# A change to a kernel

A Trainium2 kernel in Tile. Each change is traced through the code before it is run; then its result is given, and at the end why.

## The inputs

From the reference program:

~~~python
D_MODEL = 2048
BATCH = 1
SEQ = 128
DEPTH = 1
DEC_BATCH = 1
DEC_SEQ = 256
PAST_LEN = 128
GRID_W = 64
MLSTM_WIDTH = D_MODEL // 2
N_HEADS = 8
HEAD_DIM = MLSTM_WIDTH // N_HEADS
POOL_WIDTH = D_MODEL - MLSTM_WIDTH
POOL_WINDOWS = (2, 4, 8, 16)
N_POOL_GROUPS = len(POOL_WINDOWS)
POOL_GROUP_DIM = POOL_WIDTH // N_POOL_GROUPS
N_GATES = 4
PROJ_WIDTH = 4 * MLSTM_WIDTH + N_GATES * N_HEADS + POOL_WIDTH
D_FF = 4 * D_MODEL
CHUNK = 128
N_MOD = 6
EPS = 1e-6
kernel_name = "hymba_mlstm_pool_flow_step"
_drawn_inputs = setup_inputs
def setup_inputs(seed: int = 0) -> dict:
    key = jax.random.key(seed)
    ks = jax.random.split(key, 20)
    nrm = jax.random.normal
    f32 = jnp.float32
    x_prompt = nrm(ks[0], (BATCH, SEQ, D_MODEL), f32)
    x_sample = nrm(ks[1], (DEC_BATCH, DEC_SEQ, D_MODEL), f32)
    c = nrm(ks[2], (DEC_BATCH, D_MODEL), f32)
    state_C = 0.5 * nrm(ks[3], (DEC_BATCH, DEPTH, 2, N_HEADS, HEAD_DIM, HEAD_DIM), f32)
    state_n = 0.5 * nrm(ks[4], (DEC_BATCH, DEPTH, 2, N_HEADS, HEAD_DIM), f32)
    state_m = 0.5 * nrm(ks[5], (DEC_BATCH, DEPTH, 2, N_HEADS), f32)
    c_ctx = nrm(ks[6], (D_MODEL,), f32)
    w_in = nrm(ks[7], (DEPTH, D_MODEL, PROJ_WIDTH), f32) * D_MODEL ** -0.5
    ib = 0.1 * nrm(ks[8], (DEPTH, 2, N_HEADS), f32)
    fb = jnp.linspace(3.0, 6.0, N_HEADS, dtype=f32) + 0.1 * nrm(ks[9], (DEPTH, 2, N_HEADS), f32)
    gate_bias = jnp.stack([ib[:, 0], fb[:, 0], ib[:, 1], fb[:, 1]], axis=1)
    mlstm_norm_w = 1.0 + 0.1 * nrm(ks[10], (DEPTH, MLSTM_WIDTH), f32)
    pool_w = nrm(ks[11], (DEPTH, N_POOL_GROUPS, POOL_GROUP_DIM, POOL_GROUP_DIM), f32) * POOL_GROUP_DIM ** -0.5
    pool_scale = 1.0 + 0.1 * nrm(ks[12], (DEPTH, POOL_WIDTH), f32)
    w_out = nrm(ks[13], (DEPTH, MLSTM_WIDTH + POOL_WIDTH, D_MODEL), f32) * (MLSTM_WIDTH + POOL_WIDTH) ** -0.5
    ada_w = nrm(ks[14], (DEPTH, D_MODEL, N_MOD * D_MODEL), f32) * (0.5 * D_MODEL ** -0.5)
    ada_b = 0.02 * nrm(ks[15], (DEPTH, N_MOD * D_MODEL), f32)
    norm_w = 1.0 + 0.1 * nrm(ks[16], (DEPTH, 4, D_MODEL), f32)
    w1 = nrm(ks[17], (DEPTH, D_MODEL, D_FF), f32) * D_MODEL ** -0.5
    w2 = nrm(ks[18], (DEPTH, D_FF, D_MODEL), f32) * D_FF ** -0.5
    return {"x_prompt": x_prompt, "x_sample": x_sample, "c": c,
            "state_C": state_C, "state_n": state_n, "state_m": state_m,
            "c_ctx": c_ctx, "w_in": w_in, "gate_bias": gate_bias, "mlstm_norm_w": mlstm_norm_w,
            "pool_w": pool_w, "pool_scale": pool_scale, "w_out": w_out,
            "ada_w": ada_w, "ada_b": ada_b, "norm_w": norm_w, "w1": w1, "w2": w2}
def setup_inputs(seed=0):
    import zlib
    import numpy as np
    out = dict(_drawn_inputs(seed))
    spreads = {}
    factors = {'state_C': 5.431, 'state_n': 8.0, 'state_m': 8.0, 'mlstm_norm_w': 3.875}
    for name, (base, spread) in spreads.items():
        noise = np.random.default_rng([zlib.crc32(name.encode()), seed]).standard_normal(out[name].shape)
        drawn = base * np.exp(spread * noise) if base else spread * noise
        out[name] = __import__('jax').numpy.asarray(drawn.astype(out[name].dtype))
    for name, factor in factors.items():
        out[name] = (out[name] * factor).astype(out[name].dtype)
    return out
~~~

## The kernel

This version passes the check below. Parts that the changes do not touch are left out, as marked.

~~~python
from contextlib import ExitStack
import concourse.bass as bass
import concourse.tile as tile
from concourse import mybir
from concourse._compat import with_exitstack
F32 = mybir.dt.float32
F32R = mybir.dt.float32r
AF = mybir.ActivationFunctionType
ALU = mybir.AluOpType
AX = mybir.AxisListType
P = 128
D = 2048
KT = D // P
NTOK = 384
NH = 8
M = 1024
DFF = 8192
EPS = 1e-6
WINDOWS = (2, 4, 8, 16)
GROUPS = ((0, 128), (128, 384))
C_ID, C_ONE, C_SEL, C_U, C_NU, C_L, C_NL, C_PC, C_PL = 0, 1, 2, 3, 4, 5, 6, 7, 11
N_CST = 15
N_SLOT = 56
N_W = 4
N_ADA = 4
# ... lines 26 to 32 stand in the diff
def hymba_kernel(
    ctx: ExitStack,
    tc: tile.TileContext,
    x_prompt, x_sample, c, state_C, state_n, state_m, c_ctx, w_in, gate_bias, mlstm_norm_w,
    pool_w, pool_scale, w_out, ada_w, ada_b, norm_w, w1, w2, consts,
    y_prompt, y_sample, new_C, new_n, new_m,
):
    nc = tc.nc
    w_in, w_out, w1, w2, ada_w = w_in[0], w_out[0], w1[0], w2[0], ada_w[0]
# ... lines 42 to 54 stand in the diff
    cc = const.tile([P, 2, 16], F32, name="cc")
    vp_scope, pre_scope = ExitStack(), ExitStack()
# ... lines 57 to 62 stand in the diff
    vsb = [vp.tile([P, NH, 129], F32, name=f"v{i}") for i in range(3)]
    gsb = vp.tile([P, 3, 32], F32, name="gsb")
    x_tok = [pre.tile([P, D], F32, tag=f"x{i}", name=f"xtok{i}") for i in range(3)]
    for t, src in zip(x_tok, (x_prompt[0], x_sample[0, 0:128], x_sample[0, 128:256])):
        nc.sync.dma_start(t, src)
    nc.scalar.dma_start(prm[0:96, 1, :], ada_b[0].rearrange("(r p) -> r p", p=P))
    nc.scalar.dma_start(prm[0:64, 0, :], norm_w[0].rearrange("i (k p) -> (i k) p", p=P))
    nc.scalar.dma_start(prm[64:72, 0, :], mlstm_norm_w[0].rearrange("(k p) -> k p", p=P))
    nc.scalar.dma_start(prm[72:80, 0, :], pool_scale[0].rearrange("(k p) -> k p", p=P))
    gbias = const.tile([P, 32], F32, name="gbias")
    nc.gpsimd.dma_start(gbias, gate_bias[0].rearrange("g h -> (g h)").partition_broadcast(P))
    mprev = const.tile([40, 3], F32, name="mprev")
    nc.vector.memset(mprev, 0.0)
    for d in range(2):
        nc.gpsimd.dma_start(mprev[32 * d:32 * d + 8, 1 + d:2 + d], state_m[0, 0, d, :].unsqueeze(1))
    mhalf = const.tile([P, 8], F32, name="mhalf")
    nc.vector.memset(mhalf, -0.5)
    order = ExitStack()
    order.enter_context(tc.manual_schedule(engines={mybir.EngineType.PE, mybir.EngineType.DVE, mybir.EngineType.Activation}))
    cT = const.tile([P, 16, 38], F32, name="cT")
    nc.vector.memset(cT, 0.0)
    sg = const.tile([P, 2, 16], F32, name="sg")
# ... lines 85 to 94 left out
    def load_w(pieces, name, n=1024, after=(), later=None):
        raw = wp.tile([P, 1024], F32, tag="raw", name=f"raw_{name}", bufs=3)
        a = pieces[0][1].shape[1]
        rv = raw[:, 0:n].rearrange("p (a b) -> p a b", a=a)
        for off, src in pieces:
            load_w.ins = nc.sync.dma_start(rv[:, :, off:off + src.shape[2]], src).ins
        hi = wp.tile([P, 1024], F32R, tag="hi", name=f"hi_{name}", bufs=N_W)
        lo = wp.tile([P, 1024], F32R, tag="lo", name=f"lo_{name}", bufs=N_W)
# ... lines 103 to 113 left out
        nc.tensor.matmul(ps, lh, rh, start=start, stop=False)
        nc.tensor.matmul(ps, lh, rl, start=False, stop=False)
# ... lines 116 to 118 left out
    class Feed:
        def __init__(self, gen, rate):
            self.gen, self.rate, self.due = gen, rate, 0.0
        def __call__(self):
            self.due += self.rate
            while self.due >= 1.0:
                self.due -= 1.0
                next(self.gen, None)
        def finish(self):
            for _ in self.gen:
                pass
    def gemm_T(w, cols, xs, n, evac, feeds=(), korder=(0, 1, 2, 3), name="g", hold=None):
        wv = wview(w)
        acc = {}
        for g, c0 in enumerate(cols):
            for o in range(2):
                acc[g, o] = bank(f"acc_{name}_{c0}_{o}")
        for ki, kc in enumerate(korder):
            for g, c0 in enumerate(cols):
                hi, lo = load_w([(0, wv[:, 4 * kc:4 * kc + 4, c0:c0 + 256])], f"{name}_{c0}_{kc}", after=hold(ki, g) if hold else ())
                for k in range(4):
                    xh, xl = xs(4 * kc + k)
                    for o in range(2):
                        mm3(acc[g, o][:, 0:n], hi[:, k, o * P:(o + 1) * P], lo[:, k, o * P:(o + 1) * P],
                            xh[:, 0:n], xl[:, 0:n], ki == 0 and k == 0, ki == 3 and k == 3)
                for f in feeds:
                    f()
        for g, c0 in enumerate(cols):
            for o in range(2):
                evac(c0 // P + o, acc[g, o])
    def split_T(src, name, n=NTOK):
        hi, lo = slot(f"{name}h", F32R), slot(f"{name}l", F32R)
        nc.scalar.activation(hi[:, 0:n], src, AF.Copy)
        nc.vector.tensor_tensor(lo[:, 0:n], src, hi[:, 0:n].bitcast(F32), op=ALU.subtract)
        return hi, lo
    def rstd_cols(out, ss, n, scale):
        nc.vector.tensor_scalar(out, ss, scale, EPS, op0=ALU.mult, op1=ALU.add)
        nc.gpsimd.tensor_tensor(out, out, mhalf[:, 0:n], op=ALU.pow)
    def bcast_row(col, name, ps=None):
        dg = slot(f"dg_{name}")
        dgv = dg[:, 0:NTOK].rearrange("p (i t) -> p i t", t=P)
        nc.vector.tensor_tensor(dgv, ident.unsqueeze(1).to_broadcast([P, 3, P]), col.unsqueeze(2).to_broadcast([P, 3, P]), op=ALU.mult)
        ps = bank(f"bc_{name}") if ps is None else ps
        nc.tensor.matmul(ps[:, 0:NTOK], ones, dg[:, 0:NTOK], start=True, stop=True)
        return ps
    mod = const.tile([P, 6, KT, 2], F32, name="mod")
    aw = ada_w.rearrange("(p j) n -> p j n", j=16)
    def ada_mat(parts, tags=("ada",), raws=None):
        n, nk = len(parts), parts[0][2]
        w, nj = nk * P, 8 // nk
        ps = bank(f"ada_{parts[0][0]}_{parts[0][1]}")
        for b, (i, k0, _) in enumerate(parts):
            c0 = i * D + k0 * P
            for j0 in range(0, 16, nj):
                tag = tags[b % len(tags)]
# ... lines 174 to 180 stand in the diff
                    g = j % 4
                    nc.tensor.matmul(ps[32 * g:32 * g + 32, 0:w], cT[:, j, 6 - 2 * b:38 - 2 * b], raw[:, a, :],
# ... lines 183 to 189 stand in the diff
            nc.tensor.matmul(ps[:, 256 + 8 * k:256 + 8 * k + 2 * n], sb[:, k * P:(k + 1) * P], cst[:, C_SEL, 0:2 * n], start=True, stop=True)
        for b, (i, k0, _) in enumerate(parts):
            ada_finish(i, k0, nk, ps[:, 256:256 + 8 * nk].rearrange("p (k r) -> p k r", r=8)[:, :, 2 * b:2 * b + 2])
        yield
    def ada_finish(i, k0, nk, ps):
        v = mod[:, i, k0:k0 + nk, :]
        nc.vector.tensor_tensor(
            v, ps,
            abias[:, i, k0:k0 + nk].unsqueeze(2).to_broadcast([P, nk, 2]), op=ALU.add)
        if i in (1, 4):
            w = nw[:, i // 2, k0:k0 + nk].unsqueeze(2).to_broadcast([P, nk, 2])
            nc.vector.scalar_tensor_tensor(v, v, 1.0, w, op0=ALU.add, op1=ALU.mult)
        elif i in (2, 5):
            w = nw[:, 1 if i == 2 else 3, k0:k0 + nk].unsqueeze(2).to_broadcast([P, nk, 2])
            nc.vector.tensor_tensor(v, v, w, op=ALU.mult)
    def ada_vec(i, c, n, pool):
# ... lines 206 to 212 stand in the diff
        yield
        for t in range(16 // nj):
            ahead = load(t + 1) if t < 16 // nj - 1 else None
            for a in range(nj):
                for g in range(2):
                    cj = sg[:, g, nj * t + a:nj * t + a + 1]
                    if t == 0 and a == 0:
                        nc.vector.tensor_scalar(acc[:, g, :], raw[:, a, :], cj, None, op0=ALU.mult)
                    else:
                        nc.vector.scalar_tensor_tensor(acc[:, g, :], raw[:, a, :], cj, acc[:, g, :], op0=ALU.mult, op1=ALU.add)
            raw = ahead
            if ahead is not None:
                yield
        yield
        w = n // 2
        nk = w // P
        ps = bank(f"adav_{i}_{c}")
        for h in range(2):
# ... lines 231 to 237 stand in the diff
        for k in range(nk):
            nc.tensor.matmul(pf[:, 4 * k:4 + 4 * k], sb[:, k * P:(k + 1) * P], ident[:, 0:P:32], start=True, stop=True)
        for h in range(2):
            ada_finish(i, c // P + nk * h, nk, pf[:, 0:4 * nk].rearrange("p (k r) -> p k r", r=4)[:, :, 2 * h:2 * h + 2])
        yield
    ksteps = [(k, 2) for k in range(0, KT, 2)]
    NS = len(ksteps)
    def first_ada():
        for k0, nk in ksteps:
            yield from ada_mat([(0, k0, nk), (1, k0, nk)], ("ada", "lo") if k0 == 0 else ("ada",))
    ada0 = first_ada()
    pp = bank("pp")
# ... lines 250 to 252 left out
    nc.vector.tensor_copy(prmT[:, 0:80], pp[:, 96:176])
    ssq = const.tile([P, 3, 2], F32, name="ssq")
    junk = wp.tile([P, 1024], F32, tag="hi", name="junk", bufs=N_W)
    rx = const.tile([P, 3], F32, name="rx")
    for i in (0, 1, 2):
        for q in range(2):
# ... lines 259 to 265 stand in the diff
    def transpose_x(k):
        ps = bank(f"xt_{k}")
        for i in range(3):
            nc.tensor.transpose(ps[:, i * P:(i + 1) * P], x_tok[i][:, k * P:(k + 1) * P], ident)
        t = slot(f"xT{k}")
        if k % 2:
            nc.scalar.activation(t[:, 0:NTOK], ps[:, 0:NTOK], AF.Copy)
        else:
            nc.vector.tensor_copy(t[:, 0:NTOK], ps[:, 0:NTOK])
        xT.append(t)
    for op in X_ORDER:
        if op == "t":
            transpose_x(len(xT))
        elif op == "a":
            next(ada0)
        else:
            nc.vector.tensor_copy(rbc, bcast_row(rx, "rx")[:, 0:NTOK])
# ... lines 283 to 285 left out
    u_sb = [pre.tile([P, M], F32, tag=f"x{i}", name=f"u{i}") for i in range(3)]
# ... lines 287 to 289 left out
    def make_h(s, between=None):
        ts = []
        for k in range(ksteps[s][0], sum(ksteps[s])):
            t, hi, lo = slot(f"hm{k}"), slot(f"hh{k}", F32R), slot(f"hl{k}", F32R)
# ... lines 294 to 296 left out
        for n, (k, t, hi, lo) in enumerate(ts):
# ... lines 298 to 302 left out
            h.append((hi, lo))
        return i1.ins, i2.ins
    def load_chunk(s, ci, after=(), later=None):
        kind, c0, w = chunks[ci]
        ks = slice(ksteps[s][0], sum(ksteps[s]))
        if kind == "u":
            n, pieces = w, [(0, wv_in[:, ks, U0 + c0:U0 + c0 + w])]
        else:
            n, pieces = w * P, [(0, wv_in[:, ks, V0 + c0 * P:V0 + (c0 + w) * P])]
            if c0 == 6:
                pieces.append((n, wv_in[:, ks, 4 * M:4 * M + 32]))
                n += 32
        return load_w(pieces, f"{kind}_{c0}_{s}", ksteps[s][1] * n, after, later) + (n,)
# ... lines 316 to 319 left out
    order.close()
    for k in range(len(xT), KT):
        transpose_x(k)
    for s in range(NS):
        for ci, (kind, c0, w) in enumerate(chunks):
            k0, nk = ksteps[s]
# ... lines 326 to 332 stand in the diff
                for i in range(3):
                    sl = slice(i * P, (i + 1) * P)
                    nc.tensor.matmul(acc[i][:, 0:n], xh[:, sl], hi[:, k, :], start=k == 0, stop=False)
                    nc.tensor.matmul(acc[i][:, 0:n], xh[:, sl], lo[:, k, :], start=False, stop=False)
                    nc.tensor.matmul(acc[i][:, 0:n], xl[:, sl], hi[:, k, :], start=False, stop=k == nk - 1)
            for _ in range(ADA_STEPS[ci]):
# ... lines 339 to 341 left out
            for i in range(3):
                if kind == "u":
                    dst, src = u_sb[i][:, c0:c0 + w], acc[i][:, 0:n]
                else:
                    dst, src = vsb[i][:, c0:c0 + w, 0:128], acc[i][:, 0:w * P].rearrange("p (h e) -> p h e", e=P)
                if s == 0:
                    nc.scalar.activation(dst, src, AF.Copy)
                else:
                    nc.vector.tensor_tensor(dst, src, dst, op=ALU.add)
                if kind == "v" and c0 == 6:
                    nc.vector.tensor_tensor(gsb[:, i, :], acc[i][:, w * P:n], gbias if s == 0 else gsb[:, i, :], op=ALU.add)
    hx = lambda k: h[k]
    mix = [None] * KT
    def pooling():
        for gi in range(4):
            ph = []
            for ct in range(2):
# ... lines 359 to 365 stand in the diff
            for dt_ in range(2):
                ps = bank(f"poolo_{gi}_{dt_}")
                for ct in range(2):
                    s = slice(dt_ * P, (dt_ + 1) * P)
                    mm3(ps[:, 0:NTOK], hi[:, ct, s], lo[:, ct, s], ph[ct][0][:, 0:NTOK], ph[ct][1][:, 0:NTOK], ct == 0, ct == 1)
                ch = 2 * gi + dt_
                t = slot(f"mixp{ch}")
                nc.scalar.activation(t[:, 0:NTOK], ps[:, 0:NTOK], AF.Copy, scale=psc[:, ch:ch + 1])
                mix[8 + ch] = t
            yield
    tokc = ((0, 1, 2), (0, 2, 1))
    last = (127, 0)
    acol = vp.tile([P, 3, 2, 8], F32, name="acol")
    ecol = vp.tile([P, 3, 8, 2], F32, name="ecol")
    gcol = vp.tile([P, 3, 2, 8], F32, name="gcol")
    glast = vp.tile([P, 40], F32, name="glast")
    nT = vp.tile([P, 16], F32, name="nT")
    mrow = vp.tile([104, 3, P], F32R, name="mrow")
    pick = vp.tile([104, 40], F32R, name="pick")
    def gates():
        lf = vp.tile([P, 3, 2, 8], F32, name="lf")
        lt = vp.tile([P, 3, 2, 8], F32, name="lt")
# ... lines 388 to 396 left out
        for i in range(3):
            nc.vector.scalar_tensor_tensor(lf[:, i], fg[:, i], 0.0, lt[:, i], op0=ALU.min, op1=ALU.subtract)
# ... lines 399 to 401 left out
        nc.vector.scalar_tensor_tensor(pick, ident[0:104, 0:40], -1.0, ident[0:104, 64:104], op0=ALU.mult, op1=ALU.subtract)
        yield
        ps_a, ps_b = bank("ps_a"), bank("ps_b")
        tri = ((C_U, C_NU), (C_L, C_NL))
        for i in range(3):
            cols = slice(i * P, (i + 1) * P)
            for part in range(3):
                for d in range(2):
                    r = slice(32 * d, 32 * d + 8)
# ... lines 411 to 419 stand in the diff
            nc.scalar.activation(bS[r], ps_b[r, 0:NTOK].rearrange("p (i t) -> p i t", t=P), AF.Copy)
        mnew = vp.tile([40, 1], F32, name="mnew")
        for s in range(3):
            for d in range(2):
                r, i = slice(32 * d, 32 * d + 8), tokc[d][s]
                src = aS[r, i, :] if d == 0 else aS[r, i, ::-1]
                dst = mS[r, i, :] if d == 0 else mS[r, i, ::-1]
                nc.vector.tensor_tensor_scan(dst, src, src, mprev[r, i:i + 1], op0=ALU.max, op1=ALU.max)
                if s < 2:
                    out = mnew[r] if s == 0 else mprev[r, tokc[d][2]:tokc[d][2] + 1]
                    nc.vector.tensor_tensor(out, bS[r, i, last[d]:last[d] + 1], mS[r, i, last[d]:last[d] + 1], op=ALU.add)
                    if s == 0:
                        nc.gpsimd.dma_start(new_m[0, 0, d, :].unsqueeze(1), mnew[r])
        nc.scalar.activation(mrow, mS, AF.Copy)
        for d in range(2):
            r = slice(32 * d, 32 * d + 8)
            nc.vector.tensor_tensor(mrow[64 + 32 * d:72 + 32 * d], mS[r], mrow[r].bitcast(F32), op=ALU.subtract)
        for i in (1, 2):
            nc.scalar.activation(gS[0:40, i, :], mS[0:40, i, :], AF.Exp, scale=-1.0, bias=mprev[:, i:i + 1])
        nc.vector.tensor_tensor(bS[0:40], bS[0:40], mS[0:40], op=ALU.add)
        nc.scalar.activation(bS[0:40], bS[0:40], AF.Exp, scale=-1.0)
        gd = vp.tile([40, 40], F32, name="gd")
        for d, cols in ((0, slice(0, 32)), (1, slice(32, 40))):
            nc.vector.tensor_scalar(gd[:, cols], ident[0:40, cols], gS[0:40, 1 + d, last[d]:last[d] + 1], None, op0=ALU.mult)
        yield
        for src, dst in ((aS, acol), (bS, ecol), (gS, gcol)):
# ... lines 446 to 453 left out
        ps = bank("ps_n0")
# ... lines 455 to 472 left out
    def attention(hp):
# ... lines 474 to 481 left out
        ws4 = att.tile([P, 4, 2], F32, tag="ws", name=f"ws_{hp}")
# ... lines 483 to 508 left out
        def weighted(i, d, sp):
            ws = ws4[:, steps.index((i, d))]
# ... lines 511 to 526 left out
        def outputs(i):
            hs = att.tile([P, 2, P], F32, tag="hs", name=f"hs_{hp}_{i}", bufs=3)
# ... lines 529 to 612 left out
    att = att_scope.enter_context(tc.tile_pool(name="att", bufs=2))
# ... lines 614 to 634 left out
    ps = bank("ps_nout")
# ... lines 636 to 644 left out
    def accumulate_sq(src, acc, first, name):
        if first:
            nc.scalar.activation(acc[:, 0:NTOK], src, AF.Square)
        else:
            t = slot(f"sq_{name}")
            nc.scalar.activation(t[:, 0:NTOK], src, AF.Square)
            nc.gpsimd.tensor_tensor(acc[:, 0:NTOK], acc[:, 0:NTOK], t[:, 0:NTOK], op=ALU.add)
    def evac_mo(t, ps):
        if t < KT - 2:
            accumulate_sq(ps[:, 0:NTOK], sqa, t == 0, f"mo{t}")
        else:
            sqs.append(slot(f"sq_mo{t}"))
            with tc.high_priority():
                nc.scalar.activation(sqs[-1][:, 0:NTOK], ps[:, 0:NTOK], AF.Square)
        mo[t] = ps
        for u in ((t,) if t < KT - 2 else () if t == KT - 2 else (KT - 2, KT - 1)):
            m = slot(f"mo{u}")
            nc.scalar.activation(m[:, 0:NTOK], mo[u][:, 0:NTOK], AF.Copy)
            mo[u] = m
    for cols in ([0, 256], [512], [768], [1024], [1280], [1536], [1792]):
        gemm_T(w_out, cols, lambda k: mixs[k], NTOK, evac_mo, (ada1, ada2), korder=(2, 3, 0, 1), name="wo")
    ada1.finish()
# ... lines 667 to 672 stand in the diff
        for n, acc in enumerate(accs):
            for i in range(3):
                token_rstd_rows.ins = nc.tensor.matmul(
                    ps[:, 496 + 3 * n + i:497 + 3 * n + i], acc[:, i * P:(i + 1) * P], ones[:, 0:1], start=True, stop=True).ins
        r = const.tile([P, 3], F32, name=f"r_{name}")
        if na == 1:
            rstd_cols(r, ps[:, 496:499], 3, 1.0 / D)
        else:
            nc.vector.tensor_reduce(r, ps[:, 496:496 + 3 * na].rearrange("p (n i) -> p i n", i=3), axis=AX.X, op=ALU.add)
            rstd_cols(r, r, 3, 1.0 / D)
        if between is not None:
            between()
        return bcast_row(r, name, ps)
    mlp = ctx.enter_context(tc.tile_pool(name="mlp", bufs=2))
    gf_dram = dram.tile([32, P], F32, name="gf_dram")
    def norm_h2():
        for k, (hi, lo) in enumerate(h2):
            t = mlp.tile([P, NTOK], F32, tag="z", name=f"h2n{k}")
            nc.vector.tensor_tensor(t, hi[:, 0:NTOK].bitcast(F32), lo[:, 0:NTOK].bitcast(F32), op=ALU.add)
            nc.vector.tensor_tensor(t, t, r2bc, op=ALU.mult)
            for g, (a, b) in enumerate(GROUPS):
                sh = mod[:, 3, k, g:g + 1]
                nc.scalar.activation(hi[:, a:b], t[:, a:b], AF.Identity, bias=sh)
                nc.vector.scalar_tensor_tensor(lo[:, a:b], t[:, a:b], sh, hi[:, a:b].bitcast(F32), op0=ALU.add, op1=ALU.subtract)
            yield
    def evac_normed(t, ps):
        z = mlp.tile([P, NTOK], F32, tag="z", name=f"z{t}")
# ... lines 700 to 712 stand in the diff
        yield
    xr = []
# ... lines 715 to 720 stand in the diff
            for _ in range(4):
                next(gfg)
    with tc.manual_schedule(engines={mybir.EngineType.PE}):
        r1bc = token_rstd_rows([sqa, sqs[0], sqs[1]], "r1", fill)
        fill()
    sqb = slot("sqb")
# ... lines 727 to 729 left out
    def make_h2(k):
        if k < KT - N_X:
            hi, lo = slot(f"h2h{k}", F32R), slot(f"h2l{k}", F32R)
        else:
            hi, lo = (mlp.tile([P, 386], F32R, name=f"h2{c}{k}", bufs=1) for c in "hl")
        m = mo[k]
        for g, (a, b) in enumerate(GROUPS):
            nc.vector.scalar_tensor_tensor(m[:, a:b], m[:, a:b], mod[:, 2, k, g:g + 1], r1bc[:, a:b], op0=ALU.mult, op1=ALU.mult)
        nc.vector.tensor_tensor(m[:, 0:NTOK], xr[k][:, 0:NTOK], m[:, 0:NTOK], op=ALU.add)
        for g, (a, b) in enumerate(GROUPS):
            sc = mod[:, 4, k, g:g + 1]
            i1 = nc.scalar.activation(hi[:, a:b], m[:, a:b], AF.Copy, scale=sc)
            i2 = nc.vector.scalar_tensor_tensor(lo[:, a:b], m[:, a:b], sc, hi[:, a:b].bitcast(F32), op0=ALU.mult, op1=ALU.subtract)
        make_h2.ins = i1.ins, i2.ins
        nc.scalar.activation(hi[:, 384:386], mod[:, 3, k, :], AF.Copy)
        nc.vector.tensor_tensor(lo[:, 384:386], mod[:, 3, k, :], hi[:, 384:386].bitcast(F32), op=ALU.subtract)
        h2.append((hi, lo))
    def hx2(k):
# ... lines 748 to 750 left out
    def square_x1(k, eng):
        if k == 0:
            nc.scalar.activation(sqb[:, 0:NTOK], mo[k][:, 0:NTOK], AF.Square)
            return
        t = slot(f"sq_x1{k}")
        nc.scalar.activation(t[:, 0:NTOK], mo[k][:, 0:NTOK], AF.Square)
# ... lines 757 to 763 stand in the diff
                nc.gpsimd.dma_start(x1_blk[:, :, c0:c0 + 32], t[32 * b:32 * b + 32, :].rearrange("p (s c) -> p s c", c=32))
            mo[k] = None
            yield
    hid = {}
    r2bc = const.tile([P, NTOK], F32, name="r2bc")
    def evac_hid(t, ps):
        z = mlp.tile([P, NTOK], F32, tag="z", name=f"z{t}")
        bz = mlp.tile([P, 2], F32, tag="bz", name=f"bz{t}")
        nc.vector.tensor_copy(bz, ps[:, 384:386])
        nc.vector.tensor_tensor(z, ps[:, 0:NTOK], r2bc, op=ALU.mult)
        for g, (a, b) in enumerate(GROUPS):
            nc.scalar.activation(z[:, a:b], z[:, a:b], AF.Relu, bias=bz[:, g:g + 1])
        nc.vector.tensor_tensor(z, z, z, op=ALU.mult)
        hid[t] = split_T(z, f"hid{t}")
    w2v = wview(w2)
    def mlp_mm(acc, k, t, xh, xl, hi, lo, ch):
        s = slice(t * P, (t + 1) * P)
        nc.tensor.matmul(acc, xh[:, s], hi, start=k == 8 * ch, stop=False)
        nc.tensor.matmul(acc, xh[:, s], lo, start=False, stop=False)
        nc.tensor.matmul(acc, xl[:, s], hi, start=False, stop=k == 8 * ch + 7)
    def mlp_out(ch, feeds=(), done=None):
        for n in range(4):
            ws = []
            acc = [bank(f"y_{ch}_{n}_{i}") for i in range(3)] if done is None or n < 3 else None
            for k0 in range(8 * ch, 8 * ch + 8, 2):
                w = load_w([(0, w2v[:, k0:k0 + 2, n * 512:(n + 1) * 512])], f"w2_{k0}_{n}")
                ws.append(w)
                if done is None or n < 3:
                    for k in range(2):
                        for i in range(3):
                            mlp_mm(acc[i], k0 + k, i, *hid[k0 + k], w[0][:, k, :], w[1][:, k, :], ch)
                for f in feeds:
                    f()
            if done is not None and n == 3:
                return ws
            for i in range(3):
                dst = y[i][:, n * 512:(n + 1) * 512]
                if ch == 0:
                    nc.vector.tensor_copy(dst, acc[i])
                else:
                    nc.vector.tensor_tensor(dst, acc[i], dst, op=ALU.add)
                if done is not None:
                    done(i, n * 512, n * 512 + 512)
    grp = lambda n: n * 256
    late = []
    def first_side():
        for n in range(3):
            if n == 0:
                with tc.issue_after(mm3.ins):
                    next(gfg)
            yield
            for k in range(4 * n, 4 * n + 4):
                square_x1(k, nc.gpsimd)
            yield
            yield
        for k in range(12, 16):
            square_x1(k, nc.vector)
        yield
        late.append(nc.vector.tensor_copy(r2bc, token_rstd_rows([sqb], "r2")[:, 0:NTOK]).ins)
        yield
        yield
        yield from store_x1()
    def gate_late():
        while True:
            with tc.issue_after(late[0]):
# ... lines 829 to 844 stand in the diff
                gf[g, hf] = t
        for i in range(3):
            for a, b in pieces:
                x1t[i, a] = slot(f"x1t{i}_{a}")
                nc.gpsimd.dma_start(x1t[i, a][:, 0:b - a], x1_dram[i].rearrange("q t c -> (q t) c")[:, a:b])
# ... lines 850 to 856 stand in the diff
        nc.vector.tensor_tensor(y[i][:, a:b], y[i][:, a:b], gf[min(i, 1), a // 1024][:, a % 1024:a % 1024 + b - a], op=ALU.mult)
    def norm_y(i, n):
        r = ry[:, i:i + 1]
        nc.vector.tensor_reduce(r, ssy[:, i, 0:n], axis=AX.X, op=ALU.add)
        rstd_cols(r, r, 1, 1.0 / D)
    def residual(i):
        dst = y_prompt[0] if i == 0 else y_sample[0, (i - 1) * P:i * P]
        for n, (a, b) in enumerate(pieces):
            nc.vector.scalar_tensor_tensor(y[i][:, a:b], y[i][:, a:b], ry[:, i:i + 1], x1t[i, a][:, 0:b - a], op0=ALU.mult, op1=ALU.add)
            (nc.sync if n % 2 else nc.scalar).dma_start(dst[:, a:b], y[i][:, a:b])
            yield
    def last_part(ws):
        side = iter(())
        for i, a, b in ((0, 0, 512), (1, 0, 512), (2, 0, 256), (2, 256, 512)):
            acc = bank(f"y_7_3_{i}_{a}")
            for k in range(8):
                w = ws[k // 2]
                mlp_mm(acc[:, 0:b - a], 56 + k, i, *hid[56 + k], w[0][:, k % 2, a:b], w[1][:, k % 2, a:b], 7)
            dst = y[i][:, 1536 + a:1536 + b]
            nc.vector.tensor_tensor(dst, acc[:, 0:b - a], dst, op=ALU.add)
            done(i, 1536 + a, 1536 + b, side if a else iter(()))
# ... lines 878 to 880 left out
            else:
                norm_y(i, 5 if i == 2 else 4)
                for _ in side:
                    pass
                side = residual(i)
                if i == 0:
                    for _ in side:
# ... lines 888 to 908 stand in the diff
    import numpy as np
    f = np.float32
    i = np.arange(P)
    le = (i[:, None] <= i[None, :]).astype(f)
    ge = (i[:, None] >= i[None, :]).astype(f)
    s = np.zeros((P, P), f)
# ... lines 915 to 918 left out
    for row in (128, 64):
        for w in WINDOWS:
            m = np.zeros((P, P), f)
            for t in range(P):
                r0 = t // row * row
                lo, hi = max(t - w // 2, r0), min(t + w // 2, r0 + row)
                m[lo:hi, t] = 1.0 / (hi - lo)
                m[t, t] -= 1.0
            mats.append(m)
    return np.concatenate(mats, axis=1)
_INS = ['x_prompt', 'x_sample', 'c', 'state_C', 'state_n', 'state_m', 'c_ctx', 'w_in', 'gate_bias', 'mlstm_norm_w',
        'pool_w', 'pool_scale', 'w_out', 'ada_w', 'ada_b', 'norm_w', 'w1', 'w2', 'consts']
_OUTS = [((1, 128, 2048), 'float32'), ((1, 256, 2048), 'float32'), ((1, 1, 2, 8, 128, 128), 'float32'),
         ((1, 1, 2, 8, 128), 'float32'), ((1, 1, 2, 8), 'float32')]
def kernel(**inputs):
# ... lines 934 to 941 left out
    for name in _INS:
        a = _np.ascontiguousarray(inputs[name])
        arrays[f"in_{name}_dram"] = a
        args.append(nc.dram_tensor(f"in_{name}_dram", a.shape, _mybir.dt.from_np(a.dtype), kind="ExternalInput").ap())
    for i, (shape, dtype) in enumerate(_OUTS):
        dt = _mybir.dt.from_np(_np.dtype(dtype))
        args.append(nc.dram_tensor(f"out_{i}_dram", shape, dt, kind="ExternalOutput").ap())
# ... lines 949 to 952 left out
~~~

## The check

Each version is built for the chip and then run in the instruction-level simulator with its race detector on. The run must end, and the outputs must be finite and agree with the reference within bounds. A version can fail by a data race, a semaphore race, a deadlock, NaN or inf, wrong values, a read of memory that it has not written, or a refusal by the build. The simulator fills memory that was never written with NaN and refuses most reads of bytes that still belong to an earlier tile. Tile gives a tile its slot at its first write; tiles of one tag take their slots in the order in which the code first writes them, while other ready work may be reordered; a deadlock over slots is found when the kernel is built.

## Change 1, to the kernel above

~~~diff
--- before.py
+++ after.py
@@ -26,7 +26,9 @@
 N_E = 1
 ADA_STEPS = (4, 0, 5, 0, 0)
 X_ORDER = "tatatatabtatatatat"
-N_X = 2
+N_X = 4
+RATE_GF = 0.65
+S_FIRST, S_LAST = 2, 6
 RATES = (1.5, 1.3, 1.3)
 RATE_MAT = 0.35
 @with_exitstack
@@ -42,13 +44,15 @@
     const = ctx.enter_context(tc.tile_pool(name="const", bufs=1))
     wp = ctx.enter_context(tc.tile_pool(name="wp", bufs=3))
     slots = ctx.enter_context(tc.tile_pool(name="slots", bufs=N_SLOT))
+    ada_scope = ExitStack()
+    adap = [ada_scope.enter_context(tc.tile_pool(name="adap", bufs=1))]
     psum = ctx.enter_context(tc.tile_pool(name="psum", bufs=8, space=bass.MemoryType.PSUM))
     dram = ctx.enter_context(tc.tile_pool(name="dram", bufs=1, space=bass.MemoryType.DRAM))
     def slot(name, dt=F32):
         return slots.tile([P, 386], dt, tag="t", name=name)
     def bank(name):
         return psum.tile([P, 512], F32, tag="ps", name=name)
-    cst = const.tile([P, N_CST, P], F32, name="cst")
+    cst = const.tile([P, 3, P], F32, name="cst")
     cs_src = consts.rearrange("p (n q) -> p n q", q=P)
     ident = cst[:, C_ID, :]
     ones = cst[:, C_ONE, :]
@@ -57,6 +61,7 @@
     vp = vp_scope.enter_context(tc.tile_pool(name="vp", bufs=1))
     pre = pre_scope.enter_context(tc.tile_pool(name="pre", bufs=1))
     prm = pre.tile([P, 2, P], F32, name="prm")
+    masks = vp.tile([P, N_CST - 3, P], F32, name="masks")
     nc.sync.dma_start(cc[:, 0, :], c_ctx.rearrange("(p j) -> p j", j=16))
     nc.scalar.dma_start(cc[:, 1, :], c[0].rearrange("(p j) -> p j", j=16))
     nc.sync.dma_start(cst[:, 0:3], cs_src[:, 0:3])
@@ -174,7 +179,7 @@
                 if raws and tag is None:
                     raw = raws.pop(0).rearrange("p (j c) -> p j c", c=w)
                 else:
-                    raw = wp.tile([P, nj, w], F32, tag=tag, name=f"ada_raw_{i}_{k0}_{j0}", bufs=N_W if tag == "lo" else N_ADA)
+                    raw = (wp if tag == "lo" else adap[0]).tile([P, nj, w], F32, tag=tag, name=f"ada_raw_{i}_{k0}_{j0}", bufs=N_W if tag == "lo" else N_ADA)
                 nc.sync.dma_start(raw, aw[:, j0:j0 + nj, c0:c0 + w])
                 for a in range(nj):
                     j = j0 + a
@@ -183,7 +188,7 @@
                                      start=b == 0 and j < 4, stop=b == n - 1 and j >= 12)
                 if b < n - 1 or j0 + nj < 16:
                     yield
-        sb = wp.tile([P, 512], F32, tag="adasb", name=f"ada_sb_{parts[0][0]}_{parts[0][1]}", bufs=1)
+        sb = adap[0].tile([P, 512], F32, tag="adasb", name=f"ada_sb_{parts[0][0]}_{parts[0][1]}", bufs=1)
         nc.scalar.activation(sb[:, 0:w], ps[:, 0:w], AF.Copy)
         yield
         for k in range(nk):
@@ -206,7 +211,7 @@
         acc = pool.tile([P, 2, n], F32, tag="adaacc", name=f"ada_acc_{i}_{c}", bufs=1)
         c0, nj = i * D + c, 1024 // n
         def load(t):
-            raw = wp.tile([P, nj, n], F32, tag="ada", name=f"ada_raw_{i}_{c}_{t}", bufs=N_ADA)
+            raw = adap[0].tile([P, nj, n], F32, tag="ada", name=f"ada_raw_{i}_{c}_{t}", bufs=N_ADA)
             nc.sync.dma_start(raw, aw[:, nj * t:nj * t + nj, c0:c0 + n])
             return raw
         raw = load(0)
@@ -231,7 +236,7 @@
             for g in range(2):
                 r = 32 * (2 * h + g)
                 nc.tensor.matmul(ps[r:r + 32, 0:w], ones[:, 0:32], acc[:, g, h * w:(h + 1) * w], start=True, stop=True)
-        sb = wp.tile([P, 512], F32, tag="adasb", name=f"adav_sb_{i}_{c}", bufs=1)
+        sb = adap[0].tile([P, 512], F32, tag="adasb", name=f"adav_sb_{i}_{c}", bufs=1)
         nc.scalar.activation(sb[:, 0:w], ps[:, 0:w], AF.Copy)
         yield
         pf = bank(f"adaf_{i}_{c}")
@@ -259,7 +264,7 @@
             nc.scalar.activation(junk, x_tok[i][:, q * 1024:(q + 1) * 1024], AF.Square, accum_out=ssq[:, i, q:q + 1])
     xT_dram = dram.tile([P, KT, NTOK], F32, name="xT_dram")
     xT = []
-    rbc = const.tile([P, NTOK], F32, name="rbc")
+    rbc = pre.tile([P, NTOK], F32, name="rbc")
     ss = const.tile([P, 3], F32, name="ss")
     nc.vector.tensor_reduce(ss, ssq, axis=AX.X, op=ALU.add)
     rstd_cols(rx, ss, 3, 1.0 / D)
@@ -326,7 +331,7 @@
             hi, lo, n = w_first if s == 0 and ci == 0 else load_chunk(s, ci, h_ins if s == 0 else ())
             if s == NS - 1 and ci == 4:
                 with tc.issue_after(load_w.ins):
-                    nc.sync.dma_start(cst[:, 3:N_CST], cs_src[:, 3:N_CST])
+                    nc.sync.dma_start(masks, cs_src[:, 3:N_CST])
             acc = [bank(f"{kind}_{c0}_{s}_{i}") for i in range(3)]
             for k in range(nk):
                 xh, xl = h[k0 + k]
@@ -359,7 +364,7 @@
                 ps = bank(f"pool_{gi}_{ct}")
                 for i in range(3):
                     c0 = gi * 256 + ct * P
-                    nc.tensor.matmul(ps[:, i * P:(i + 1) * P], u_sb[i][:, c0:c0 + P], cst[:, (C_PC if i == 0 else C_PL) + gi, :], start=True, stop=True)
+                    nc.tensor.matmul(ps[:, i * P:(i + 1) * P], u_sb[i][:, c0:c0 + P], masks[:, (C_PC if i == 0 else C_PL) + gi - 3, :], start=True, stop=True)
                 ph.append(split_T(ps[:, 0:NTOK], f"p{gi}{ct}"))
             hi, lo = load_w([(0, pool_w[0, gi].rearrange("(k p) n -> p k n", p=P))], f"pw{gi}", n=512)
             yield
@@ -411,9 +416,9 @@
                     if part == 0:
                         nc.tensor.matmul(ps_a[r, cols], gv[:, i, d, 0, :], ident, start=True, stop=False)
                     elif part == 1:
-                        nc.tensor.matmul(ps_a[r, cols], lf[:, i, d, :], cst[:, tri[d][1], :], start=False, stop=True)
+                        nc.tensor.matmul(ps_a[r, cols], lf[:, i, d, :], masks[:, tri[d][1] - 3, :], start=False, stop=True)
                     else:
-                        nc.tensor.matmul(ps_b[r, cols], lf[:, i, d, :], cst[:, tri[d][0], :], start=True, stop=True)
+                        nc.tensor.matmul(ps_b[r, cols], lf[:, i, d, :], masks[:, tri[d][0] - 3, :], start=True, stop=True)
         for d in range(2):
             r = slice(32 * d, 32 * d + 8)
             nc.vector.tensor_copy(aS[r], ps_a[r, 0:NTOK].rearrange("p (i t) -> p i t", t=P))
@@ -667,6 +672,7 @@
     ada2.finish()
     att_scope.close()
     vp_scope.close()
+    ada_scope.close()
     def token_rstd_rows(accs, name, between=None):
         ps = bank(f"tr_{name}")
         na = len(accs)
@@ -700,13 +706,30 @@
         nc.scalar.activation(z, ps[:, 0:NTOK], AF.Relu)
         nc.vector.tensor_tensor(z, z, z, op=ALU.mult)
         hid[t] = split_T(z, f"hid{t}")
+    z_even = []
+    def evac_pair(t, ps):
+        z = mlp.tile([P, NTOK], F32, tag="z", name=f"z{t}")
+        nc.scalar.activation(z, ps[:, 0:NTOK], AF.Relu)
+        nc.scalar.activation(z, z, AF.Square)
+        if t % 2 == 0:
+            z_even.append(z)
+            return
+        z0, s = z_even.pop(), mlp.tile([P, NTOK], F32, tag="z", name=f"s{t}")
+        a11, a21, a12, a22 = z0[:, P:2 * P], z0[:, 2 * P:], z[:, P:2 * P], z[:, 2 * P:]
+        s1, s2, s4 = (s[:, i * P:(i + 1) * P] for i in range(3))
+        tt = nc.vector.tensor_tensor
+        tt(s1, a21, a22, op=ALU.add)
+        tt(a21, a11, a21, op=ALU.subtract)
+        tt(s2, s1, a11, op=ALU.subtract)
+        tt(s4, a12, s2, op=ALU.subtract)
+        hid[t - 1], hid[t], hid["s", t] = split_T(z0, f"hid{t - 1}"), split_T(z, f"hid{t}"), split_T(s, f"hs{t}")
     y = [mlp.tile([P, D], F32, name=f"y{i}", bufs=1) for i in range(3)]
     def gate_f():
         yield from ada_mat([(5, 0, 2), (5, 2, 2)], ("ada", None), [y[i][:, 1024 * n:1024 * n + 1024] for i in range(2) for n in range(2)])
         for q in (1, 2, 3):
-            yield from ada_vec(5, 512 * q, 512, mlp)
+            yield from ada_vec(5, 512 * q, 512, adap[0])
         ps = bank("gfT")
-        t = mlp.tile([32, P], F32, name="gfT", bufs=1)
+        t = adap[0].tile([32, P], F32, name="gfT", bufs=1)
         nc.tensor.transpose(ps[0:32, 0:P], mod[:, 5].rearrange("p k g -> p (k g)"), ident)
         nc.vector.tensor_copy(t, ps[0:32, 0:P])
         nc.gpsimd.dma_start(gf_dram, t)
@@ -715,6 +738,8 @@
     for k in range(KT):
         xr.append(slot(f"xTr{k}"))
         nc.gpsimd.dma_start(xr[k][:, 0:NTOK], xT_dram[:, k, :])
+    gate_scope = ExitStack()
+    adap[0] = gate_scope.enter_context(tc.tile_pool(name="adap2", bufs=1))
     gfg = gate_f()
     def fill():
         with tc.issue_after(token_rstd_rows.ins):
@@ -757,7 +782,7 @@
         eng.tensor_tensor(sqb[:, 0:NTOK], sqb[:, 0:NTOK], t[:, 0:NTOK], op=ALU.add)
     def store_x1():
         for k in range(KT):
-            t = mlp.tile([P, NTOK], F32, tag="x1b", name=f"x1b{k}")
+            t = adap[0].tile([P, NTOK], F32, tag="x1b", name=f"x1b{k}", bufs=2)
             nc.vector.transpose(t, mo[k][:, 0:NTOK])
             for b in range(4):
                 c0 = k * P + 32 * b
@@ -829,16 +854,19 @@
                 if next(gfg, "end") == "end":
                     return
             yield
-    fx, ff, fn = Feed(first_side(), 1.0), Feed(gate_late(), 0.2), Feed(norm_h2(), 1.0)
+    fx, ff, fn = Feed(first_side(), 1.0), Feed(gate_late(), RATE_GF), Feed(norm_h2(), 1.0)
     gemm_T(w1, [grp(0), grp(1), grp(2)], hx2, 386, evac_hid, (fx,), name="w1", hold=lambda ki, g: make_h2.ins if ki == 1 and g == 0 else ())
     gemm_T(w1, [grp(3)], hx2, 386, evac_hid, (fx,), name="w1")
+    tails = []
     pieces = [(a, min(a + NTOK, D)) for a in range(0, D, NTOK)]
     gf = {}
     x1t = {}
     def load_tail():
+        tail = ctx.enter_context(tc.tile_pool(name="tail", bufs=1))
+        tails.append(tail)
         for g in range(2):
             for hf in range(2):
-                t = wp.tile([P, 1024], F32, tag="ada", name=f"gf{g}{hf}", bufs=N_ADA)
+                t = tail.tile([P, 1024], F32, name=f"gf{g}{hf}")
                 nc.gpsimd.dma_start(
                     t.rearrange("p (k c) -> p k c", c=P),
                     gf_dram.rearrange("(k g) c -> g k c", g=2)[g, 8 * hf:8 * hf + 8].partition_broadcast(P))
@@ -850,7 +878,7 @@
     ssy = mlp.tile([P, 3, 5], F32, name="ssy", bufs=1)
     ry = mlp.tile([P, 3], F32, name="ry", bufs=1)
     def done(i, a, b, side=iter(())):
-        jk = mlp.tile([P, 512], F32, tag="jk", name=f"jky{i}_{a}", bufs=1)
+        jk = tails[0].tile([P, 512], F32, tag="jk", name=f"jky{i}_{a}", bufs=1)
         n = a // 512 + (a % 512 > 0)
         nc.scalar.activation(jk[:, 0:b - a], y[i][:, a:b], AF.Square, accum_out=ssy[:, i, n:n + 1])
         next(side, None)
@@ -888,21 +916,115 @@
                         pass
         for _ in side:
             pass
+    def mlp_seven(ch, n, strp, r16, r7):
+        k0, c0, first = 8 * ch, 512 * n, ch == S_FIRST
+        raws = {}
+        for m, (r, c) in enumerate(((0, 0), (1, 0), (1, 1), (0, 1))):
+            pool, tag = ((wp, "raw"), (strp, "raw2"))[m % 2]
+            raws[r, c] = pool.tile([P, 1024], F32, tag=tag, name=f"w2_{ch}_{n}_{r}{c}", bufs=3)
+            nc.sync.dma_start(raws[r, c].rearrange("p (j q) -> p j q", q=256),
+                              w2v[:, k0 + r:k0 + 8:2, c0 + 256 * c:c0 + 256 * c + 256])
+        b11, b21, b22, b12 = raws.values()
+        banks = {m: bank(f"y_{ch}_{n}_{m}") for m in ("x7", "yz", "16", "23", "45")}
+        def split(raw, name):
+            hi = wp.tile([P, 1024], F32R, tag="hi", name=f"hi_{ch}_{n}_{name}", bufs=N_W)
+            lo = wp.tile([P, 1024], F32R, tag="lo", name=f"lo_{ch}_{n}_{name}", bufs=N_W)
+            nc.scalar.activation(hi, raw, AF.Copy)
+            nc.vector.tensor_tensor(lo, raw, hi.bitcast(F32), op=ALU.subtract)
+            return hi, lo
+        def product(m, half, row, tok, w, start=True, stop=True):
+            acc = banks[m][:, 256 * half:256 * half + 256]
+            for j in range(4):
+                t = k0 + 2 * j
+                xh, xl = hid["s", t + 1] if row == 2 else hid[t + row]
+                xh, xl = xh[:, tok * P:(tok + 1) * P], xl[:, tok * P:(tok + 1) * P]
+                wh, wl = (v[:, 256 * j:256 * j + 256] for v in w)
+                nc.tensor.matmul(acc, xh, wh, start=start and j == 0, stop=False)
+                nc.tensor.matmul(acc, xh, wl, start=False, stop=False)
+                nc.tensor.matmul(acc, xl, wh, start=False, stop=stop and j == 3)
+        def add(dst, m, half=None):
+            src = banks[m] if half is None else banks[m][:, 256 * half:256 * half + 256]
+            nc.vector.tensor_tensor(dst, src, dst, op=ALU.add)
+        ys = [y[i][:, c0:c0 + 512] for i in range(3)]
+        tt = nc.vector.tensor_tensor
+        if first:
+            tt(ys[1][:, 256:], ys[1][:, 256:], ys[2][:, 256:], op=ALU.subtract)
+        w = split(b11, "b11")
+        product("x7", 0, 0, 0, w)
+        product("16", 0, 0, 1, w)
+        tt(b11, b12, b11, op=ALU.subtract)
+        w = split(b21, "b21")
+        product("yz", 0, 1, 0, w)
+        product("23", 0, 1, 1, w)
+        yx = ys[0].rearrange("p (a q) -> p a q", a=2)
+        tt(yx, banks["x7"][:, 0:256].unsqueeze(1).to_broadcast([P, 2, 256]), yx, op=ALU.add)
+        w = split(b22, "b22")
+        product("yz", 1, 1, 0, w, stop=False)
+        product("23", 1, 2, 2, w)
+        tt(b12, b22, b12, op=ALU.subtract)
+        w = split(b11, "t1")
+        product("yz", 1, 0, 0, w, start=False)
+        product("45", 1, 2, 0, w)
+        tt(b22, b22, b11, op=ALU.subtract)
+        w = split(b12, "t3")
+        product("x7", 1, 0, 2, w)
+        add(ys[1], "23")
+        tt(b21, b21, b22, op=ALU.subtract)
+        w = split(b22, "t2")
+        product("16", 1, 2, 1, w)
+        add(ys[0], "yz")
+        w = split(b21, "t4")
+        product("45", 0, 1, 2, w)
+        if first:
+            nc.scalar.activation(r7[:, n], banks["x7"][:, 256:], AF.Copy)
+            nc.scalar.activation(r16[:, n], banks["16"], AF.Copy)
+        else:
+            add(r7[:, n], "x7", 1)
+            add(r16[:, n], "16")
+        add(ys[2], "45")
+    def seven_done(n, r16, r7):
+        tt = nc.vector.tensor_tensor
+        ys = [y[i][:, 512 * n:512 * n + 512] for i in range(3)]
+        r1, r6, v = r16[:, n, 0:256], r16[:, n, 256:], r7[:, n]
+        tt(ys[1][:, 0:256], ys[1][:, 0:256], r1, op=ALU.add)
+        tt(r6, r6, r1, op=ALU.add)
+        tt(v, v, r6, op=ALU.add)
+        tt(r6, r6, ys[2][:, 256:], op=ALU.add)
+        tt(ys[1][:, 256:], ys[1][:, 256:], r6, op=ALU.add)
+        y2 = ys[2].rearrange("p (a q) -> p a q", a=2)
+        tt(y2, y2, v.unsqueeze(1).to_broadcast([P, 2, 256]), op=ALU.add)
+    def w1_group(g, feeds=(), n=NTOK):
+        ch = g // 4
+        evac = evac_hid if n == 386 else evac_pair if S_FIRST <= ch <= S_LAST else evac_normed
+        gemm_T(w1, [grp(g)], hx2, n, evac, feeds, name="w1")
     for ch in range(8):
-        if ch == 0:
-            gemm_T(w1, [grp(4)], hx2, 386, evac_hid, (ff, fx), name="w1")
-        elif ch < 7:
-            gemm_T(w1, [grp(4 * ch + 4)], hx2, NTOK, evac_normed, (ff, fx), name="w1")
-        if ch == 6:
-            ff.finish()
-        if ch == 7:
+        if ch < S_FIRST:
+            w1_group(4 * ch + 4, (ff, fx), 386 if ch == 0 else NTOK)
+            mlp_out(ch, (ff, fx, fn) if ch == 0 else (ff, fx))
+            if ch == 0:
+                fn.finish()
+            for g in range(1, 4):
+                w1_group(4 * ch + 4 + g, (ff,))
+        elif ch <= S_LAST:
+            if ch == S_FIRST:
+                ff.finish()
+                gate_scope.close()
+                str_scope = ExitStack()
+                strp = str_scope.enter_context(tc.tile_pool(name="strp", bufs=1))
+                r16, r7 = strp.tile([P, 4, 512], F32, name="r16"), strp.tile([P, 4, 256], F32, name="r7")
+            for n in range(4):
+                mlp_seven(ch, n, strp, r16, r7)
+                if n == 1:
+                    w1_group(4 * ch + 4)
+            if ch == S_LAST:
+                for n in range(4):
+                    seven_done(n, r16, r7)
+                str_scope.close()
+            for g in range(1, 4):
+                w1_group(4 * ch + 4 + g)
+        else:
             load_tail()
-        ws = mlp_out(ch, (ff, fx, fn) if ch == 0 else (ff, fx), done if ch == 7 else None)
-        if ch == 0:
-            fn.finish()
-        if ch < 7:
-            for g in range(1, 4):
-                gemm_T(w1, [grp(4 * ch + 4 + g)], hx2, NTOK, evac_normed, (ff,), name="w1")
+            ws = mlp_out(ch, (), done)
     with tc.manual_schedule(engines={mybir.EngineType.DVE}):
         last_part(ws)
 def _consts():
~~~

### Trace

1. Hunks in diff order:
   - Constants: `N_X` goes from 2 to 4; `RATE_GF`, `S_FIRST, S_LAST = 2, 6` are added.
   - Pools: `adap` opens between `slots` and `psum`; `cst` shrinks to 3 blocks.
   - `masks` [P,12,P] is added in `vp`.
   - Tags "ada" and "adasb" move from `wp` to `adap[0]`.
   - `rbc` moves to `pre`.
   - The late consts load writes `masks`; pooling and gates read `masks[..., -3]`.
   - `ada_scope.close()` follows `vp_scope.close()`.
   - `evac_pair` is new: tag "z" of `mlp`, and three `split_T` calls.
   - `gate_f`: the accumulator and `gfT` move to `adap[0]`.
   - `adap2` opens after the xr loads.
   - `store_x1`: "x1b" moves to `adap[0]` with bufs=2.
   - The feed rate changes; the `tail` pool takes the `gf` and `jk` tiles.
   - `mlp_seven`, `seven_done`, `w1_group` and a new chunk loop are added, with `strp`, five banks per call, `r16` and `r7`.

2. Mask indices. The columns C_U..C_NL are 3..6, C_PC is 7..10 and C_PL is 11..14. Less 3 they run 0..11, inside the 12 blocks that `nc.sync.dma_start(masks, cs_src[:, 3:N_CST])` fills. Readers are in pooling and gates, after the s == NS - 1, ci == 4 load in code order, so Tile tracks the read after write. The printed reads all carry the shift.

3. Moved ada pool. Is a tile asked for from `adap[0]` after its pool closes? `ada1.finish()` and `ada2.finish()` precede `ada_scope.close()`. `gate_f` is a generator, and its first `next(gfg)` stands in `fill`, after `adap[0]` has been rebound to `adap2`. `ff.finish()` precedes `gate_scope.close()` at ch 2. `store_x1` also uses `adap[0]`: `fx` is fed by 12 + 4 w1 calls and more in chunks 0 and 1 at rate 1.0. Its 16 yields sit among about 16 + 4 + 16 + 4 + 16 calls, so it should run out by then. This closes.

4. Algebra of `mlp_seven`. `raws.values()` follows insertion: (0,0), (1,0), (1,1), (0,1), so b11, b21, b22, b12. After `evac_pair`, z0 holds tok0, A11, S3 = A11-A21; z holds tok0, A12, A22; s holds S1, S2, S4. The in-place weights become T1 = b12-b11, T3 = b22-b12, T2 = b22-T1 and b21-T2 = -T4. Products: "16" is P1 and P6, "23" is P2 and P3, "45" is -P4 and P5, "x7" half 1 is P7. The token 0 block uses A0·b11 added to both halves, then A0·T1 + A1·b22 on the right, which gives A0·b12 + A1·b22. Right.

5. `seven_done`. The left of ys[1] gets P2+P1. r6 = P6+P1, v = P7+r6. Then r6 adds the right of ys[2], which holds P5 plus the old y2; at S_FIRST the old y2 was subtracted from the right of ys[1], so it cancels. ys[2] adds v to both halves: U3-P4 and U3+P5. Values are right.

6. PSUM within one bank. "yz" half 1 opens with start=True after half 0 has ended, then continues with `start=False` on T1; between them only "23" and "45" are written. The Trainium skill's PSUM page says that `first_mm` clears bits of the bank and not data, so the finished half 0 stands, and no other start in the "yz" bank cuts the open group. Five banks per call out of 8 leave three. This closes.

7. Weight tags. "raw" and "raw2" have bufs=3 and hold two tiles each per call. "hi" and "lo" have 4 and at most a few are live at once, since each pair is consumed by the products right after its split. No slot is held across a wait for its own tag.

8. Slots "t", 56 of them. `h2` with N_X = 4 takes 12 × 2 = 24. A Winograd chunk of `hid` takes 8 × 2 plus 4 × 2 for s, so 24. The group at n == 1 adds 6 of the next chunk: 54. This fits.

9. Tag "z" of `mlp`. The pool is `tc.tile_pool(name="mlp", bufs=2)`, and no printed "z" request gives its own bufs, so the tag has two slots. Run `evac_pair` for the first pair: `w1_group(8)`, reached from ch = 1 with g = 9 - 1 - 4·1 - 4 still to be settled.

10. Correction of that index: in ch = 1 only g = 1, 2, 3 follow, giving groups 9, 10, 11; group 8 comes from `w1_group(4 * ch + 4, ...)` at ch = 1's head. 8 // 4 = 2 is at least S_FIRST, so group 8 takes `evac_pair`, with t = 16 then 17.

11. First trip, t = 16: `z16` is written by the Relu and takes one slot; Square rewrites it; it goes into `z_even` and the function returns, with no last read yet. t = 17: `z17` is written and takes the second slot. Earlier z tiles have been released by then, and need to be. Then `s` is a third tile of tag "z", and its first write is `tt(s1, a21, a22, op=ALU.add)`.

12. Can `s17` get a slot? It needs z16 or z17 released, which needs all their accessors done. Accessors of z16 still to come: `tt(a21, a11, a21, ...)`, `tt(s2, s1, a11, ...)` and `split_T(z0, ...)`. The second reads s1, the very write that is waiting. Accessors of z17: `tt(s4, a12, s2, ...)`, which needs s2 and so s1, and `split_T(z, ...)`. Both occupied slots wait on s1, and s1 waits on either slot. No reordering helps, since the edges are data dependencies: s1 → s2 → release of z16, and s1 → s2 → s4 → release of z17.

13. Could another slot exist? Tag "z" gets its count from the pool, 2; `norm_h2`, `evac_normed` and `evac_hid` ask for it the same way. No hunk touches that pool line. The cycle stands.

14. Space after the `mlp` pool opens: slots 87808, wp 45056, y 24576, z 3072, the extra h2 tiles 12544, strp 24576 give 197632 bytes of about 212992. That leaves about 15,200 for `const` and the small tiles; the printed const tiles are well below it. With adap2 instead, 26112 for strp's 24576, it is 199168. No refusal is evident; the earlier phase's total cannot be formed.

15. Forecast: algebra, masks, banks and "t" slots hold. The first pair sent to `evac_pair` needs three live tiles of a two-slot tag, on every schedule. The slot deadlock should be found when the kernel is built, before any value is computed.

Verdict before the run: it deadlocks (chance of passing: 4 in 100).

### Result

The version deadlocked.

~~~text
DeadlockException: Deadlock detected!
Tile s17_8668 (needed by I-8669, InstTensorTensor from kernel.py::721) is waiting for a slot of tag 'z' of pool 'mlp' (bufs=2); all of that tag's slots are held by z16_8662, z17_8665.
Tile w2_2_1_01_9789 (needed by I-9790, InstDMACopy from kernel.py::925) is waiting for a slot of tag 'raw2' of pool 'strp' (bufs=3); all of that tag's slots are held by w2_2_0_01_9605, w2_2_0_10_9601, w2_2_1_10_9785.
Tile hi_2_0_t3_9729 (needed by I-9731, InstActivation from kernel.py::932) is waiting for a slot of tag 'hi' of pool 'wp' (bufs=4); all of that tag's slots are held by hi_2_0_b11_9613, hi_2_0_b21_9642, hi_2_0_b22_9671, hi_2_0_t1_9700.
Tile raw_w1_3072_0_9969 (needed by I-9970, InstDMACopy from kernel.py::105) is waiting for a slot of tag 'raw' of pool 'wp' (bufs=3); all of that tag's slots are held by w2_2_0_11_9603, w2_2_1_00_9783, w2_2_1_11_9787.
If the tiles on a line above must be live at the same time, raise bufs= for their tag or give some of them another tag.
  line 1071, in kernel: with _tile.TileContext(nc) as tc:
~~~

## Trying a fix

Steps 11 to 13 found it: `s17_8668`, written by I-8669, waits for a slot of `z`, and `z16_8662` and `z17_8665` hold both of that tag's bufs=2. Giving `s` its own tag supplies the third live tile and leaves the shared `z` rotation unchanged.

~~~diff
--- before.py
+++ after.py
@@ -715,5 +715,5 @@
             z_even.append(z)
             return
-        z0, s = z_even.pop(), mlp.tile([P, NTOK], F32, tag="z", name=f"s{t}")
+        z0, s = z_even.pop(), mlp.tile([P, NTOK], F32, tag="zs", name=f"s{t}", bufs=1)
         a11, a21, a12, a22 = z0[:, P:2 * P], z0[:, 2 * P:], z[:, P:2 * P], z[:, 2 * P:]
         s1, s2, s4 = (s[:, i * P:(i + 1) * P] for i in range(3))
~~~

The sums can now be written while both `z` tiles live; each later `s` waits only for the previous pair's splits, which wait for no later `s`. The new tag costs 1536 bytes: step 14's totals become 199168 with `strp` and 200704 with `adap2`, still below about 212,800 before `const`. The other three message lines wait for `hid` of chunk 2, so they should clear. Risks are a left-out allocation and values never yet computed. Chance of passing: 82 in 100.

The patched version passed the check.

The run confirms that the "zs" tile breaks the cycle and still fits, and it bears out masks, algebra and banks for these inputs; the patched version was not run on a chip. The patch cures the fault and keeps the whole change. With one "zs" slot, the next pair's sums wait for the previous `s` to be split. No other printed place needs the same mend.

## Why change 1 failed

The deciding rule is Tile's stated behaviour: tiles of one tag share `bufs` slots, and a slot is taken at the first write and freed only after the tile's last access. Before the change, `evac_normed` and `evac_hid` took one "z" tile per call, and `norm_h2` one per `k`, and each finished with it before asking for the next, so no tile's release depended on a later tile of the tag.

On a chip. The build stops while the instructions are being ordered, so no program exists and nothing reaches a chip.

The trace in hindsight. The forecast was right, and step 12 decided it.

Step 6 is false in a detail: "between them only "23" and "45" are written". Between the b22 and T1 products of "yz" half 1 only "23" half 1 is written; "45" half 1 comes after T1. The conclusion is untouched, since neither shares the "yz" bank.

Step 7's last sentence is too strong as worded: the message has w2_2_1_10 holding a "raw2" slot while w2_2_1_01, of the same call, waits for one. That wait alone is no cycle, since the two tiles of the earlier call that hold the other slots do not depend on it. The `bufs` of "hi", "raw" and "raw2" are unchanged in the patched version, so those lines of the message were downstream of the "z" cycle.

To carry over. When a change makes code ask for a tile while it still holds others of the same tag, count the tiles that must be live together against that tag's `bufs`. If all of that tag's slots are held and the release of every tile that holds one depends on the new tile's first write, no order of the ready work can place it.
